# Scheduling changes at the kernel's edges: warm-up matmuls, weight preparation in the first feed-forward's last down projection, the branch merge, and a finer split of the final row group

A Trainium2 kernel in Tile, reviewed for correctness before it was run.

## The reference

~~~python
import jax
import jax.numpy as jnp
from jax import lax
D_MODEL = 1024
BATCH = 1
SEQ = 512
DEPTH = 1
HEAD_DIM = 64
NSA_HEADS = 8
NSA_KV = 2
SWA_HEADS = 8
SWA_KV = 1
CMP_STRIDE = 16
CMP_LEN = 2 * CMP_STRIDE
CMP_HIDDEN = 256
SEL_LEN = 64
SEL_TOPN = 16
SEL_LOCAL = 2
NSA_WINDOW = 512
SWA_WINDOW = 128
Q_BLOCK = 128
D_FF = 2816
ROPE_THETA = 10000.0
RMS_EPS = 1e-6
FFN_HALF = 0.5
NEG_INF = -1e30
FORCE = 1e9
NSA_Q_W = NSA_HEADS * HEAD_DIM
NSA_KV_W = NSA_KV * HEAD_DIM
NSA_GATE_W = 3 * NSA_HEADS
SWA_Q_W = SWA_HEADS * HEAD_DIM
SWA_KV_W = SWA_KV * HEAD_DIM
IN_WIDTHS = (NSA_Q_W, NSA_KV_W, NSA_KV_W, NSA_KV_W, NSA_KV_W, NSA_KV_W, NSA_KV_W, NSA_GATE_W,
             SWA_Q_W, SWA_KV_W, SWA_KV_W, D_MODEL, D_MODEL)
kernel_name = 'hybrid_nsa_swa_sink_macaron'
def _split_points():
    pts, acc = [], 0
    for w in IN_WIDTHS[:-1]:
        acc += w
        pts.append(acc)
    return pts
def _rmsnorm(x, g):
    xf = x.astype(jnp.float32)
    y = xf * lax.rsqrt(jnp.mean(xf * xf, axis=-1, keepdims=True) + RMS_EPS)
    return (y * g.astype(jnp.float32)).astype(x.dtype)
def _swiglu(x, w_gate, w_up, w_down):
    return (jax.nn.silu(x @ w_gate) * (x @ w_up)) @ w_down
def _rope(x, pos):
    half = HEAD_DIM // 2
    inv_freq = ROPE_THETA ** (-jnp.arange(half, dtype=jnp.float32) / half)
    ang = pos.astype(jnp.float32)[..., None] * inv_freq
    cos = jnp.cos(ang)[:, :, None, :]
    sin = jnp.sin(ang)[:, :, None, :]
    xf = x.astype(jnp.float32)
    x1, x2 = xf[..., :half], xf[..., half:]
    return jnp.concatenate([x1 * cos - x2 * sin, x2 * cos + x1 * sin], axis=-1).astype(x.dtype)
def _banded_attention(q, k, v, window, sink):
    B, S, H, D = q.shape
    G = k.shape[2]
    R = H // G
    nb = S // Q_BLOCK
    pad = -(-window // Q_BLOCK) * Q_BLOCK
    L = pad + Q_BLOCK
    kp = jnp.pad(k, ((0, 0), (pad, 0), (0, 0), (0, 0)))
    vp = jnp.pad(v, ((0, 0), (pad, 0), (0, 0), (0, 0)))
    idx = jnp.arange(nb)[:, None] * Q_BLOCK + jnp.arange(L)[None, :]
    kb = kp[:, idx]
    vb = vp[:, idx]
    qb = q.reshape(B, nb, Q_BLOCK, G, R, D)
    s = jnp.einsum('bnqgrd,bnkgd->bngrqk', qb, kb).astype(jnp.float32) * (D ** -0.5)
    qpos = jnp.arange(nb)[:, None] * Q_BLOCK + jnp.arange(Q_BLOCK)[None, :]
    kpos = idx - pad
    diff = qpos[:, :, None] - kpos[:, None, :]
    mask = (diff >= 0) & (diff < window) & (kpos[:, None, :] >= 0)
    s = jnp.where(mask[None, :, None, None], s, NEG_INF)
    if sink is None:
        p = jax.nn.softmax(s, axis=-1)
    else:
        sk = sink.astype(jnp.float32).reshape(G, R)[None, None, :, :, None, None]
        m = jnp.maximum(jnp.max(s, axis=-1, keepdims=True), sk)
        e = jnp.exp(s - m)
        p = e / (jnp.sum(e, axis=-1, keepdims=True) + jnp.exp(sk - m))
    o = jnp.einsum('bngrqk,bnkgd->bnqgrd', p.astype(vb.dtype), vb)
    return o.reshape(B, S, H, D)
def _compress(kv, pe, w1, w2):
    B, S, G, D = kv.shape
    c = kv.reshape(B, S // CMP_STRIDE, CMP_STRIDE, G, D)
    blocks = jnp.concatenate([c[:, :-1], c[:, 1:]], axis=2)
    blocks = blocks + pe[None, None, :, None, :]
    n_cmp = blocks.shape[1]
    flat = blocks.transpose(0, 1, 3, 2, 4).reshape(B, n_cmp, G, CMP_LEN * D)
    return jax.nn.gelu(flat @ w1) @ w2
def _nsa(q, k_cmp, v_cmp, k_slc, v_slc, k_win, v_win, gates, pos, pe_k, wk1, wk2, pe_v, wv1, wv2):
    B, S, H, D = q.shape
    G = NSA_KV
    R = H // G
    scale = D ** -0.5
    n_sel = S // SEL_LEN
    n_top = min(SEL_TOPN, n_sel)
    nb = S // Q_BLOCK
    qg = q.reshape(B, S, G, R, D)
    t = jnp.arange(S)
    kc = _compress(k_cmp, pe_k, wk1, wk2)
    vc = _compress(v_cmp, pe_v, wv1, wv2)
    n_cmp = kc.shape[1]
    kc = _rope(kc, pos[:, CMP_LEN - 1::CMP_STRIDE])
    end = jnp.arange(n_cmp) * CMP_STRIDE + CMP_LEN - 1
    vis = end[None, :] <= t[:, None]
    s = jnp.einsum('bsgrd,bcgd->bgrsc', qg, kc).astype(jnp.float32) * scale
    s = jnp.where(vis, s, NEG_INF)
    p_cmp = jnp.where(vis, jax.nn.softmax(s, axis=-1), 0.0)
    o_cmp = jnp.einsum('bgrsc,bcgd->bsgrd', p_cmp.astype(vc.dtype), vc)
    cs = jnp.arange(n_cmp) * CMP_STRIDE
    ss = jnp.arange(n_sel) * SEL_LEN
    overlap = jnp.clip(jnp.minimum(cs[:, None] + CMP_LEN, ss[None, :] + SEL_LEN)
                       - jnp.maximum(cs[:, None], ss[None, :]), 0, None).astype(jnp.float32) / CMP_LEN
    imp = jnp.einsum('bgrsc,cj->bgsj', p_cmp, overlap)
    blk = jnp.arange(n_sel)[None, :]
    tb = (t // SEL_LEN)[:, None]
    forced = (blk == 0) | ((tb - blk >= 0) & (tb - blk < SEL_LOCAL))
    imp = jnp.where(forced, FORCE, jnp.where(blk > tb, -FORCE, imp))
    _, sel = lax.top_k(imp, n_top)
    kT = k_slc.transpose(0, 2, 1, 3)
    vT = v_slc.transpose(0, 2, 1, 3)
    offs = jnp.arange(SEL_LEN)
    gather = jax.vmap(jax.vmap(lambda a, i: a[i]))
    def one_block(args):
        qb, selb, tq = args
        idx = (selb[..., None] * SEL_LEN + offs).reshape(B, G, Q_BLOCK, n_top * SEL_LEN)
        kb = gather(kT, idx)
        vb = gather(vT, idx)
        sc = jnp.einsum('bqgrd,bgqtd->bgrqt', qb, kb).astype(jnp.float32) * scale
        m = (idx <= tq[None, None, :, None])[:, :, None]
        pr = jax.nn.softmax(jnp.where(m, sc, NEG_INF), axis=-1)
        return jnp.einsum('bgrqt,bgqtd->bqgrd', pr.astype(vb.dtype), vb)
    qs = qg.reshape(B, nb, Q_BLOCK, G, R, D).transpose(1, 0, 2, 3, 4, 5)
    sels = sel.reshape(B, G, nb, Q_BLOCK, n_top).transpose(2, 0, 1, 3, 4)
    tqs = t.reshape(nb, Q_BLOCK)
    o_slc = lax.map(one_block, (qs, sels, tqs))
    o_slc = o_slc.transpose(1, 0, 2, 3, 4, 5).reshape(B, S, G, R, D)
    o_win = _banded_attention(q, k_win, v_win, NSA_WINDOW, None).reshape(B, S, G, R, D)
    g = jax.nn.sigmoid(gates.astype(jnp.float32)).reshape(B, S, 3, G, R, 1)
    o = (g[:, :, 0] * o_cmp.astype(jnp.float32) + g[:, :, 1] * o_slc.astype(jnp.float32)
         + g[:, :, 2] * o_win.astype(jnp.float32))
    return o.astype(q.dtype).reshape(B, S, H * D)
def setup_inputs(seed: int = 0) -> dict:
    key = jax.random.key(seed)
    ks = jax.random.split(key, 24)
    f32 = jnp.float32
    def w(k, shape, fan_in):
        return jax.random.normal(k, shape, f32) * fan_in ** -0.5
    def gain(k, shape):
        return 1.0 + 0.02 * jax.random.normal(k, shape, f32)
    w_in_width = sum(IN_WIDTHS)
    return {
        'x': jax.random.normal(ks[0], (BATCH, SEQ, D_MODEL), f32),
        'positions': jnp.broadcast_to(jnp.arange(SEQ, dtype=jnp.int32), (BATCH, SEQ)),
        'norm_ffn1': gain(ks[1], (DEPTH, D_MODEL)),
        'ffn1_gate': w(ks[2], (DEPTH, D_MODEL, D_FF), D_MODEL),
        'ffn1_up': w(ks[3], (DEPTH, D_MODEL, D_FF), D_MODEL),
        'ffn1_down': w(ks[4], (DEPTH, D_FF, D_MODEL), D_FF),
        'norm_mix': gain(ks[5], (DEPTH, D_MODEL)),
        'w_in': w(ks[6], (DEPTH, D_MODEL, w_in_width), D_MODEL),
        'cmp_pe_k': 0.1 * jax.random.normal(ks[7], (DEPTH, CMP_LEN, HEAD_DIM), f32),
        'cmp_k_w1': w(ks[8], (DEPTH, CMP_LEN * HEAD_DIM, CMP_HIDDEN), CMP_LEN * HEAD_DIM),
        'cmp_k_w2': w(ks[9], (DEPTH, CMP_HIDDEN, HEAD_DIM), CMP_HIDDEN),
        'cmp_pe_v': 0.1 * jax.random.normal(ks[10], (DEPTH, CMP_LEN, HEAD_DIM), f32),
        'cmp_v_w1': w(ks[11], (DEPTH, CMP_LEN * HEAD_DIM, CMP_HIDDEN), CMP_LEN * HEAD_DIM),
        'cmp_v_w2': w(ks[12], (DEPTH, CMP_HIDDEN, HEAD_DIM), CMP_HIDDEN),
        'swa_sinks': jax.random.normal(ks[13], (DEPTH, SWA_HEADS), f32),
        'w_branch_a': w(ks[14], (DEPTH, NSA_Q_W, D_MODEL), NSA_Q_W),
        'w_branch_b': w(ks[15], (DEPTH, SWA_Q_W, D_MODEL), SWA_Q_W),
        'w_out': w(ks[16], (DEPTH, D_MODEL, D_MODEL), D_MODEL),
        'norm_ffn2': gain(ks[17], (DEPTH, D_MODEL)),
        'ffn2_gate': w(ks[18], (DEPTH, D_MODEL, D_FF), D_MODEL),
        'ffn2_up': w(ks[19], (DEPTH, D_MODEL, D_FF), D_MODEL),
        'ffn2_down': w(ks[20], (DEPTH, D_FF, D_MODEL), D_FF),
        'norm_final': gain(ks[21], (D_MODEL,)),
    }
def reference(x, positions, norm_ffn1, ffn1_gate, ffn1_up, ffn1_down, norm_mix, w_in,
              cmp_pe_k, cmp_k_w1, cmp_k_w2, cmp_pe_v, cmp_v_w1, cmp_v_w2, swa_sinks,
              w_branch_a, w_branch_b, w_out, norm_ffn2, ffn2_gate, ffn2_up, ffn2_down, norm_final):
    B, S, _ = x.shape
    pts = _split_points()
    h = x
    for i in range(DEPTH):
        h = h + FFN_HALF * _swiglu(_rmsnorm(h, norm_ffn1[i]), ffn1_gate[i], ffn1_up[i], ffn1_down[i])
        u = _rmsnorm(h, norm_mix[i])
        (nq, kc, vc, ksl, vsl, kwn, vwn, ng, sq, sk, sv, ga, gb) = jnp.split(u @ w_in[i], pts, axis=-1)
        nq = _rope(nq.reshape(B, S, NSA_HEADS, HEAD_DIM), positions)
        kc = kc.reshape(B, S, NSA_KV, HEAD_DIM)
        vc = vc.reshape(B, S, NSA_KV, HEAD_DIM)
        ksl = _rope(ksl.reshape(B, S, NSA_KV, HEAD_DIM), positions)
        vsl = vsl.reshape(B, S, NSA_KV, HEAD_DIM)
        kwn = _rope(kwn.reshape(B, S, NSA_KV, HEAD_DIM), positions)
        vwn = vwn.reshape(B, S, NSA_KV, HEAD_DIM)
        o_a = _nsa(nq, kc, vc, ksl, vsl, kwn, vwn, ng, positions,
                   cmp_pe_k[i], cmp_k_w1[i], cmp_k_w2[i], cmp_pe_v[i], cmp_v_w1[i], cmp_v_w2[i])
        sq = _rope(sq.reshape(B, S, SWA_HEADS, HEAD_DIM), positions)
        sk = _rope(sk.reshape(B, S, SWA_KV, HEAD_DIM), positions)
        sv = sv.reshape(B, S, SWA_KV, HEAD_DIM)
        o_b = _banded_attention(sq, sk, sv, SWA_WINDOW, swa_sinks[i]).reshape(B, S, SWA_Q_W)
        merged = jax.nn.sigmoid(ga) * (o_a @ w_branch_a[i]) + jax.nn.sigmoid(gb) * (o_b @ w_branch_b[i])
        h = h + merged @ w_out[i]
        h = h + FFN_HALF * _swiglu(_rmsnorm(h, norm_ffn2[i]), ffn2_gate[i], ffn2_up[i], ffn2_down[i])
    return _rmsnorm(h, norm_final)
_drawn_inputs = setup_inputs
def setup_inputs(seed=0):
    import zlib
    import numpy as np
    out = dict(_drawn_inputs(seed))
    spreads = {}
    factors = {'norm_ffn1': 6.123,
     'norm_mix': 8.0,
     'cmp_pe_k': 8.0,
     'cmp_pe_v': 21.508,
     'swa_sinks': 64.0,
     'norm_ffn2': 7.318,
     'norm_final': 7.504}
    for name, (base, spread) in spreads.items():
        noise = np.random.default_rng([zlib.crc32(name.encode()), seed]).standard_normal(out[name].shape)
        drawn = base * np.exp(spread * noise) if base else spread * noise
        out[name] = jnp.asarray(drawn.astype(out[name].dtype))
    for name, factor in factors.items():
        out[name] = (out[name] * factor).astype(out[name].dtype)
    return out
~~~

## The kernel before

This version passed the check below.

Parts that the change does not touch are left out, as marked.

~~~python
import math
from contextlib import ExitStack
import concourse.bass as bass
import concourse.tile as tile
from concourse import mybir
from concourse._compat import with_exitstack
F32 = mybir.dt.float32
F32R = mybir.dt.float32r
I32 = mybir.dt.int32
AF = mybir.ActivationFunctionType
OP = mybir.AluOpType
AX = mybir.AxisListType
S = 512
D = 1024
KD = D // 128
DFF = 2816
NF = DFF // 128
EPS = 1e-6
THIRDS = ((0, 8), (8, 16), (16, 22))
WIN = 3992
C_Q, C_KC, C_SLC, C_WIN, C_GATE, C_SQ, C_SK, C_GA, C_GB = 0, 512, 768, 1024, 1280, 1304, 1816, 1944, 2968
BIG = 1e30
GB_EARLY = 1, 3, 5, 7
NEVER = 1e9
STEPS = (1, 0), (5, 0), (2, 0), (1, 1), (5, 1), (2, 1), (6, 0), (6, 1), (3, 0), (3, 1), (4, 0), (4, 1), (7, 0), (7, 1)
LAST_ROWS = 0, 1, 4, 5, 2, 3
LAST_ORDER = 0, 1, 4, 5, 2, 3
TOP = 3e38
PI = 3.1415925
HALF_PI = math.pi / 2
TWO_PI = 2 * math.pi
MAGIC = 1.5 * 2.0 ** 23
# ... lines 33 to 40 left out
WRAP = math.remainder(65536.0, TWO_PI)
TWO_PI_PARTS = parts(TWO_PI)
WRAP_PARTS = parts(WRAP)
def f32(ap):
    return ap.bitcast(F32)
class Weights:
    SLOTS = 4
    AHEAD = 2
    RAW = 4
    def __init__(self, tc, ctx):
        self.nc = tc.nc
        self.raw_pool = ctx.enter_context(tc.tile_pool(name="wraw", bufs=self.RAW))
        pool = ctx.enter_context(tc.tile_pool(name="wring", bufs=1))
        self.hi = pool.tile([128, self.SLOTS, 8, 128], F32R, name="whi")
        self.lo = pool.tile([128, self.SLOTS, 8, 128], F32R, name="wlo")
# ... lines 56 to 68 left out
    def early(self, pool, sums):
# ... lines 70 to 72 left out
        def load(n):
            if n < len(order):
                ap, nk = self.blocks[order[n]]
                raw[n] = [pool.tile([128, nk, 128], F32, name="eraw", bufs=4)]
                nc.sync.dma_start(raw[n][0], ap)
                return
            raw[n] = [pool.tile([128, 8, 128], F32, name="eraw", bufs=4) for _ in range(2)]
            for t, ap in zip(raw[n], sums[n - len(order)][0]):
                nc.sync.dma_start(flat(t), ap)
        def work(n):
            x, y = out[n] = [pool.tile([128, 8, 128], F32R, name=name) for name in ("ehi", "elo")]
# ... lines 84 to 114 left out
    def load(self, n):
        while len(self.raw) <= n and len(self.raw) < len(self.blocks):
# ... lines 117 to 120 left out
            t = self.raw_pool.tile([128, 8, 128], F32, name="raw")
# ... lines 122 to 132 left out
    def split(self, i, k0, k1):
        self.high(i, k0, k1)
        self.low(i, k0, k1, self.nc.vector)
    def prep(self, n):
        while self.prepped <= n and self.prepped < len(self.blocks):
            i = self.prepped
# ... lines 139 to 167 left out
def dram(ap, offset, pattern):
    return bass.AP(tensor=ap.tensor, offset=ap.offset + offset, ap=pattern)
def cols(w, width, r0, nk, c0, n):
    return dram(w, r0 * width + c0, [[width, 128], [128 * width, nk], [1, n]])
ORDER = """
# ... lines 173 to 230 left out
class Schedule:
    SEM = {"pe": 0.2, "act": 0.05, "dve": 0.05, "pool": 0.08, "sp": 2.0, "store": 0.0}
    TO_POOL = 0.1
# ... lines 234 to 293 left out
def layer(ctx, tc, a, out):
    nc = tc.nc
    tensor, scalar, vector, gpsimd = nc.tensor, nc.scalar, nc.vector, nc.gpsimd
    const = ctx.enter_context(tc.tile_pool(name="const", bufs=1))
    main = ctx.enter_context(tc.tile_pool(name="main", bufs=1))
    psum = ctx.enter_context(tc.tile_pool(name="psum", bufs=2, space=bass.MemoryType.PSUM))
    W = Weights(tc, ctx)
    ctx.enter_context(tc.manual_schedule())
    turn = [0]
    def acc(filler=True):
        turn[0] += 1
        return psum.tile([128, 512], F32, name="acc" if filler else ("acc", "o", "s")[turn[0] % 3])
    def tbank(dtype=F32):
        return psum.tile([128, 4, 128], dtype, name="tp")
    def pool(name, bufs=1, side="left"):
        return tc.tile_pool(name=name, bufs=bufs, side=side, reuse_waits="tile")
# ... lines 310 to 321 left out
    def quarter(f0, m, g):
# ... lines 323 to 326 left out
        return dram(a["ffn2_down"], (f0 + 4 * g + j) * 128 * D + k * 512, [[D, 128], [256 * D, 2], [1, 512]])
    def plan_ffn(n, begun=0, rows=()):
        for f0, f1 in THIRDS:
            for f in range(max(f0, begun), f1):
# ... lines 331 to 340 left out
            for d in range(KD):
                W.plan(cols(a[f"ffn{n}_down"], D, f0 * 128, f1 - f0, d * 128, 128), f1 - f0)
    def plan_in(c0, n, early=False):
        for c in range(c0, c0 + n, 128):
            W.plan(cols(a["w_in"], WIN, 0, KD, c, 128), KD, early)
# ... lines 346 to 373 left out
    uh = main.tile([128, KD, S], F32R, name="uh")
    ul = main.tile([128, KD, S], F32R, name="ul")
    G = main.tile([128, 16, S], F32R, name="G")
    sqacc = main.tile([128, S], F32, name="sqacc")
    r_b = main.tile([128, S], F32, name="r_b")
    ident = const.tile([128, 128], F32, name="ident")
    ident_r = const.tile([128, 128], F32R, name="ident_r")
    ones = const.tile([128, 128], F32, name="ones")
    mhalf = const.tile([128, 4], F32, name="mhalf")
    vector.memset(ones, 1.0)
    vector.memset(mhalf, -0.5)
    gpsimd.affine_select(ident, ones, pattern=[[-1, 128]], compare_op=OP.is_equal, fill=0.0, base=0,
                         channel_multiplier=1)
    cols_c = const.tile([128, 68], F32, name="cols_c")
    gains = cols_c[:, 0:32].rearrange("p (n k) -> p n k", n=4)
    pe = cols_c[:, 32:64].rearrange("p (n j) -> p n j", n=2)
    pos = cols_c[:, 64:68]
    cos = const.tile([128, 5, 64], F32, name="cos")
    sin = const.tile([128, 5, 64], F32, name="sin")
    w2 = const.tile([128, 2, 2, 64], F32, name="w2")
    sink = const.tile([128, 2, 8], F32, name="sink")
    mask_n = const.tile([128, 512], F32, name="mask_n")
    mask_s = const.tile([128, 256], F32, name="mask_s")
    mask_c = const.tile([128, 4, 32], F32, name="mask_c")
    seen = const.tile([128, 1], F32, name="seen")
    fold = const.tile([128, 192], F32, name="fold")
    s2, fold_e, fold_o = fold[:, 64:128], fold[:, 64:192], fold[:, 0:128]
    def build_masks():
        gpsimd.memset(mask_n, 0.0)
        gpsimd.affine_select(mask_n, mask_n, pattern=[[-1, 512]], compare_op=OP.is_ge, fill=BIG, base=384,
                             channel_multiplier=1)
        gpsimd.memset(mask_s, 0.0)
        gpsimd.affine_select(mask_s, mask_s, pattern=[[-1, 256]], compare_op=OP.is_ge, fill=BIG, base=128,
                             channel_multiplier=1)
        gpsimd.affine_select(mask_s, mask_s, pattern=[[1, 256]], compare_op=OP.is_gt, fill=BIG, base=0,
                             channel_multiplier=-1)
        gpsimd.memset(mask_c, 0.0)
        gpsimd.affine_select(mask_c, mask_c, pattern=[[128, 4], [-16, 32]], compare_op=OP.is_ge, fill=BIG,
                             base=-31, channel_multiplier=1)
        gpsimd.affine_select(seen, ones[:, :1], pattern=[[0, 1]], compare_op=OP.is_ge, fill=0.0, base=-31,
                             channel_multiplier=1)
        gpsimd.memset(fold, 0.0)
    def rope_tables(p):
        inv = p.tile([128, 32], F32, name="inv")
        nc.scalar.dma_start(inv, dram(a["inv_freq"], 0, [[0, 128], [1, 32]]))
        pc = p.tile([128, 1], I32, name="pc")
# ... lines 420 to 422 left out
        p5 = p.tile([128, 5], F32, name="p5")
        vector.tensor_copy(p5[:, :4], pos)
        vector.tensor_copy(p5[:, 4:5], pc)
        def t(name):
            return p.tile([128, 5, 32], F32, name=name)
# ... lines 428 to 443 left out
        yield
        for part, c in zip(TWO_PI_PARTS, WRAP_PARTS):
            vector.tensor_scalar(m, n, c, None, op0=OP.mult)
            less(m, q, part, m)
# ... lines 448 to 466 left out
    def square(d):
        if d == 0:
            scalar.activation(sqacc, h[:, d], AF.Square)
        else:
            sq = temp.tile([128, S], F32, name="turn_a")
            scalar.activation(sq, h[:, d], AF.Square)
            gpsimd.tensor_tensor(sqacc, sqacc, sq, op=OP.add)
    def norm_col():
        ps = tbank()
        for t in range(4):
            mm(ps[:, 0, t:t + 1], sqacc[:, t * 128:(t + 1) * 128], ones[:, :1], True, True)
        return col_of(ps[:, 0, :4])
    def col_of(sums):
        v = temp.tile([128, 4], F32, name="nv", bufs=1)
        vector.tensor_scalar(v, sums, 1.0 / D, EPS, op0=OP.mult, op1=OP.add)
        y = temp.tile([128, 4], F32, name="ny", bufs=1)
        gpsimd.tensor_tensor(y, v, mhalf, op=OP.pow)
        b = temp.tile([128, 4], F32, name="nb", bufs=1)
        vector.tensor_tensor(b, y, y, op=OP.mult)
        vector.tensor_tensor(b, b, v, op=OP.mult)
        vector.tensor_scalar(b, b, -0.5, 1.5, op0=OP.mult, op1=OP.add)
        col = temp.tile([128, 4], F32, name="rcol", bufs=1)
        vector.tensor_tensor(col, y, b, op=OP.mult)
        return col
    def norm_rows(col):
        dg = sqacc.rearrange("p (t c) -> p t c", t=4)
        for t in range(4):
            vector.tensor_scalar(dg[:, t], ident, col[:, t:t + 1], None, op0=OP.mult)
        ps = tbank()
        for t in range(4):
            mm(ps[:, t], ones, dg[:, t], True, True)
        scalar.copy(r_b, flat(ps))
    def mm3(ps, w, x, n, amid=None):
        (wh, wl), (xh, xl) = w, x
        for k in range(n):
            if amid is not None and k == n * 3 // 4:
                amid()
            mm(ps, wh[:, k], xh(k), k == 0, False)
# ... lines 505 to 508 left out
    def swiglu(pg, pu, j):
        z = temp.tile([128, S], F32, name="z")
        vector.tensor_tensor(z, pg, r_b, op=OP.mult)
        s = temp.tile([128, S], F32, name="s")
        scalar.activation(s, z, AF.Silu)
        t = temp.tile([128, S], F32, name="t")
        vector.tensor_tensor(t, pu, r_b, op=OP.mult)
        g = temp.tile([128, S], F32, name="g")
        vector.tensor_tensor(g, s, t, op=OP.mult)
        split(G[:, j], G[:, 8 + j], g)
    def ffn(after, begun, side, sums, early):
        norm = {}
        def col():
            norm["col"] = col_of(sums)
        def rows():
            norm_rows(norm["col"])
            for j, b in enumerate(begun):
                swiglu(*b, j)
        for third, (f0, f1) in enumerate(THIRDS):
            for f in range(f0 + (len(begun) if f0 == 0 else 0), f1):
                first = f == len(begun)
                pg = acc(False)
                mm3(pg, W.next(), u_in, KD, col if first else None)
                pu = acc(False)
                mm3(pu, W.next(), u_in, KD, rows if first else None)
                swiglu(pg, pu, f - f0)
                next(side, None)
                next(early, None)
            for d in range(KD):
                po = acc(False)
                mm3(po, W.next(), g_in, f1 - f0)
                vector.scalar_tensor_tensor(h[:, d], po, 0.5, h[:, d], op0=OP.mult, op1=OP.add)
                if third < 2 and d in (2, 5):
                    next(early, None)
                if third == 2:
                    after(d)
    hd = tc.dram_tile([KD, 128, S], F32, name="hd")
    with pool("h1") as h_pool, pool("temp1", 2) as temp, pool("tables") as tables, ExitStack() as starting:
        start = starting.enter_context(pool("start"))
        h = h_pool.tile([128, KD, S], F32, name="h")
        x = start.tile([128, 4, D], F32, name="x")
        rows = tables.tile([128, 128], F32, name="rows")
        posi = tables.tile([128, 128], I32, name="posi")
        w_in0 = start.tile([128, KD, 2, 256], F32, name="w_in0")
# ... lines 553 to 555 left out
        for d0, d1 in ((0, 1), (1, 2), (2, 4), (4, 6), (6, 8)):
            nc.sync.dma_start(x[:, :, d0 * 128:d1 * 128],
                              dram(a["x"], d0 * 128, [[D, 128], [128 * D, 4], [1, (d1 - d0) * 128]]))
            for i, n in enumerate(("ffn1_gate", "ffn1_up")):
                if d0 == 0 and i == 0:
                    continue
                nc.sync.dma_start(w_in0[:, d0:d1, i], cols(a[n], DFF, d0 * 128, d1 - d0, 0, 256))
        def load_rest():
            for i, n in enumerate(("norm_mix", "norm_ffn2", "norm_final")):
                nc.sync.dma_start(rows[8 * i + 8:8 * i + 16], dram(a[n], 0, [[128, 8], [1, 128]]))
            for i, n in enumerate(("cmp_pe_k", "cmp_pe_v")):
                nc.sync.dma_start(rows[32 + 16 * i:48 + 16 * i], dram(a[n], 0, [[128, 16], [1, 128]]))
            nc.sync.dma_start(posi[64:68], dram(a["positions"], 0, [[128, 4], [1, 128]]))
            for i, n in enumerate(("cmp_k_w2", "cmp_v_w2")):
                nc.sync.dma_start(w2[:, i], dram(a[n], 0, [[64, 128], [128 * 64, 2], [1, 64]]))
            nc.sync.dma_start(sink[:, 0], dram(a["swa_sinks"], 0, [[0, 128], [1, 8]]))
        def rows_in(n):
            ps = tbank()
            tensor.transpose(ps[:, 0, :n], rows[:n], ident[:n, :n])
            vector.tensor_copy(cols_c[:, :n], ps[:, 0, :n])
        begun = [[acc(False) for _ in range(2)] for _ in range(2)]
        def keep_busy(n):
            for i in range(n):
                tensor.transpose(begun[1][1][:, i % 4 * 128:i % 4 * 128 + 128], ones, ident)
        keep_busy(5)
        rows_in(8)
        keep_busy(2)
        def x_in(d):
            ps = tbank()
            for t in range(4):
                tensor.transpose(ps[:, t], x[:, t, d * 128:(d + 1) * 128], ident)
            g = gains[:, 0, d:d + 1]
            src = w_in0[:, d].rearrange("p m (f c) -> p f m c", f=2)
            hi, lo = (w[:, :, d].rearrange("p (f m) c -> p f m c", f=2) for w in (W.hi, W.lo))
            scalar.activation(uh[:, d], flat(ps), AF.Identity, scale=g)
            scalar.copy(hi, src)
            vector.scalar_tensor_tensor(ul[:, d], flat(ps), g, f32(uh[:, d]), op0=OP.mult, op1=OP.subtract)
            vector.tensor_tensor(lo, src, f32(hi), op=OP.subtract)
            vector.tensor_copy(h[:, d], flat(ps))
        sums0 = tables.tile([128, 4], F32, name="sums0")
        x_sq = start.tile([128, D], F32, name="x_sq")
        def sum_squares(t):
            scalar.activation(x_sq, x[:, t], AF.Square, accum_out=sums0[:, t:t + 1])
        PAIRS = [(f, m) for f in range(2) for m in range(2)]
        def begin(pairs, k, parts=range(3)):
            for n in parts:
                for f, m in pairs:
                    s = 2 * f + m
                    w = (W.hi, W.hi, W.lo)[n][:, s, k]
                    mm(begun[f][m], w, (uh, ul, uh)[n][:, k], k == 0 and n == 0, k == KD - 1 and n == 2)
        x_in(0)
        keep_busy(4)
        begin(PAIRS, 0, (0,))
        x_in(1)
        begin(PAIRS, 0, (1, 2))
        vector.tensor_copy(ident_r, ident)
        for d in range(KD - 2):
            if d:
                begin(PAIRS, d)
            x_in(d + 2)
            if d >= 2:
                sum_squares(d - 2)
        W.load(2)
        load_rest()
        for pairs, d in ((PAIRS[:2], 6), (PAIRS[:2], 7), (PAIRS[2:], 6), (PAIRS[2:], 7)):
            begin(pairs, d)
        def side_work():
            yield
            build_masks()
            yield
            vector.tensor_copy(fold[0:64, 64:128], ident[0:64, 0:64])
            vector.tensor_copy(fold[64:128, 64:128], ident[64:128, 64:128])
            yield
            yield
# ... lines 630 to 635 left out
        def to_mix(d):
            norm_in(d, 1)
            nc.sync.dma_start(hd[d], h[:, d])
        starting.close()
        with pool("stage", 2) as stage:
            ffn(to_mix, begun, side_work(), sums=sums0, early=W.early(stage, sums_of_pairs))
    with ExitStack() as mixing:
        temp = mixing.enter_context(pool("temp2", 2))
        qk = mixing.enter_context(pool("qk"))
        ks_t = qk.tile([128, 2, S], F32R, name="ks_t")
        vs = qk.tile([128, 4, 128], F32R, name="vs")
        kc_t = qk.tile([128, 2, 64], F32R, name="kc_t")
        vc = qk.tile([128, 2, 128], F32R, name="vc")
        gate = qk.tile([128, 4, 24], F32, name="gate")
        nrow = qk.tile([128, 4], F32, name="nrow")
        att_stack = mixing.enter_context(ExitStack())
        kvp = att_stack.enter_context(pool("kv"))
        k_t = kvp.tile([128, 2, 2, 2, S], F32R, name="k_t")
        v = kvp.tile([128, 2, 4, 2, 128], F32R, name="v")
        att = att_stack.enter_context(pool("att", side="right"))
        pbuf = att.tile([128, 3, 4 * S], F32, name="pbuf")
        pts = att.tile([128, 2, 2, S], F32R, name="pts")
        zero = temp.tile([128, S], F32, name="turn_b")
        gpsimd.memset(zero[64:128], 0.0)
        scalar.copy(vc[64:128], zero[64:128, :256].rearrange("p (a c) -> p a c", a=2))
        for i in range(2):
# ... lines 662 to 667 left out
        SQ, NQ = 0, 8
# ... lines 669 to 671 left out
        def kcv_done(t0, ps):
            o = kcv[:, t0].rearrange("p a (two d) -> p a two d", two=2)
            p = heads(ps)[:, 0, :, None, :].to_broadcast([128, 4, 2, 64])
            c = col[:, t0:t0 + 1]
            if t0 % 2:
                vector.tensor_scalar(o, p, c, None, op0=OP.mult)
# ... lines 678 to 680 left out
        kcv_ps = [psum.tile([128, 512], F32, name=n)[:, None, :256] for n in "ooss"]
        for k in range(KD):
            for t in range(4):
                o, ts = kcv_ps[t][:, 0], slice(t * 128, t * 128 + 128)
                mm(o, uh[:, k, ts], hi[:, :, k], k == 0, False)
                mm(o, uh[:, k, ts], lo[:, :, k], False, False)
                mm(o, ul[:, k, ts], hi[:, :, k], False, k == KD - 1)
            if k == 3:
                col = norm_col()
            if k == 6:
                norm_rows(col)
                vector.tensor_scalar(nrow, col, -1.0, None, op0=OP.mult)
                rb = col[:, :, None].to_broadcast([128, 4, 64])
                for table in (cos, sin):
                    vector.tensor_tensor(table[:, :4], table[:, :4], rb, op=OP.mult)
# ... lines 696 to 702 left out
        PREP, FILL, FETCH = -2, 9000, 5.0
        engine = {"dve": vector, "pool": gpsimd}
        fill = [None]
        used, prepped = {}, {}
# ... lines 707 to 713 left out
        def prepare(first, n):
            for half in range(2):
                for i in range(first, first + n):
                    if i in W.stored:
                        if half == 0:
                            prepped[i, 0] = prepped[i, 1] = task(("sp", FETCH), lambda i=i: W.fetch(i),
                                                                 (used.get(i - W.SLOTS),), rank=PREP)
                        continue
                    if i < W.prepped:
                        prepped[i, half] = None
                        continue
                    nk = W.blocks[i][1] // 2
                    k = slice(half * nk, half * nk + nk)
                    us = nk * 128 / 960 + 0.07
                    t = task(("act", us + 0.04), lambda i=i, k=k: W.high(i, k.start, k.stop), (used.get(i - W.SLOTS),),
                             rank=PREP)
                    def low(e, i=i, k=k, half=half):
                        W.low(i, k.start, k.stop, engine[e])
                        if half:
                            W.load(i + W.RAW)
                    x = prepped[i, half] = task(either(us, 0.12), low, (t, *((last_low[0], prepped[i, 0]) if half else ())), rank=PREP)
                    if half:
                        last_low[0] = x
        pos = [W.pos]
        def take_blocks(n):
            first = pos[0]
            pos[0] += n
            prepare(first, n)
            s = first % W.SLOTS
# ... lines 743 to 748 left out
        class Bank:
            def get(self, name, dtype=F32, shape=(128, 512)):
                if not hasattr(self, "ps"):
                    self.ps = psum.tile(list(shape), dtype, name=name)
                return self.ps
        def project(done):
            first, hi, lo = take_blocks(2)
            for t0 in (0, 2):
                b = Bank()
                for t in range(2):
                    ts = slice((t0 + t) * 128, (t0 + t) * 128 + 128)
                    for k in range(0, KD, 2):
                        def emit(t=t, k=k, ts=ts, b=b):
                            ps = b.get("acc").rearrange("p (t c) -> p t c", t=2)
                            for j in (k, k + 1):
                                mm(ps[:, t], uh[:, j, ts], hi[:, :, j], j == 0, False)
# ... lines 765 to 770 left out
        def rope(src, t0, nt, nh):
            n = nt * nh * 64
            o, b = (temp.tile([128, S], F32, name=x)[:, :n].rearrange("p (t a d) -> p t a d", t=nt, a=nh)
# ... lines 774 to 836 left out
        def q_done(slot0, wait=()):
            def done(t0, ps, b, x):
# ... lines 839 to 841 left out
                def high():
                    s.ql = temp.tile([128, 2, 4, 128], F32R, name="ql", bufs=1)
# ... lines 844 to 890 left out
        def compress_in(ix):
            out = []
            for g in range(2):
# ... lines 894 to 902 left out
                def add(bank=bank, s=s):
                    s.full = temp.tile([128, S], F32, name="turn_a").rearrange("p (j b) -> p j b", j=16)
# ... lines 905 to 920 left out
        def compress(ix, r, ins):
# ... lines 922 to 939 left out
            bank = Bank()
            def sums():
                ps = bank.get("tp", F32, (128, 4, 128))
                for c in range(2):
# ... lines 944 to 995 left out
        def gate_early(d):
# ... lines 997 to 1006 left out
            def out():
                z = temp.tile([128, S], F32, name="turn_a")
# ... lines 1009 to 1029 left out
        def nsa_units(g, order=range(4)):
            for i in order:
                o = Bank()
                for ty in (0, 1, 2):
# ... lines 1034 to 1050 left out
                    yield u
        def swa_units(half):
            for i in range(4):
                u = Unit()
# ... lines 1055 to 1077 left out
        def least(u, hs, b):
            if u.ty == 2:
                u.sm = att.tile([128, 4, 32], F32, name="sm", bufs=2)
# ... lines 1081 to 1099 left out
        def invert(u, hs):
            h0 = slice(hs[0], hs[-1] + 1)
            if u.ty == 3:
                vector.tensor_tensor(u.sum[:, h0], u.sum[:, h0], u.e[:, h0], op=OP.add)
# ... lines 1104 to 1118 left out
        def begin(u):
            u.m, u.sum, u.c = (att.tile([128, 4], F32, name=x, bufs=6) for x in ("m", "sum", "c"))
            if u.ty == 3:
                u.e = att.tile([128, 4], F32, name="e", bufs=3)
                u.p = pbuf[:, 0, p_turn[3] * 1024:p_turn[3] * 1024 + 4 * u.n].rearrange("p (a n) -> p a n", a=4)
                p_turn[3] ^= 1
            elif u.ty == 2:
                u.p = att.tile([128, 4, 32], F32, name="pc", bufs=2)
# ... lines 1127 to 1129 left out
        def attend(units):
            s_last = t_last = v_last = None
            for n, u in enumerate(units):
                ring = {2: r_pc, 3: r_pw}.get(u.ty, r_p)
                per = 4 if u.n <= 128 else 2 if u.n <= 256 else 1
                rank = n
                cs = []
                for h0 in range(0, 4, per):
                    hs = list(range(h0, h0 + per))
# ... lines 1139 to 1145 left out
                    after = [s_last, q_ready[u.slot], u.k_ready]
                    if first and u.ty < 2:
                        u.order = nsa_count[0]
                        nsa_count[0] += 1
# ... lines 1150 to 1159 left out
                    if u.ty != 2:
                        x = task({"dve": per * (0.26 + u.n * 0.55e-3),
                                  "pool": per * (0.26 + u.n * (3.4e-3 if u.ty == 3 else 1e-3))},
                                 lambda e, u=u, hs=hs: weigh(u, hs, engine[e]), (x,), rank=rank)
                    cs.append(x)
                w = 32 if u.ty == 2 else 128
                for kb in range(u.nb):
                    b = Bank()
                    p = Turned()
                    def t_emit(u=u, kb=kb, b=b, w=w):
                        ps = b.get("tp", F32, (128, 4, 128))
                        for hd in range(4):
                            tensor.transpose(ps[:w, hd], u.p[:, hd, kb * w:kb * w + w], ident)
                    t_last = task(("pe", 0.45), t_emit, (t_last, *cs), rank=rank, take=[(r_tp, b)],
                                  give=[(ring, u)] if kb == u.nb - 1 else ())
                    if u.ty == 3 and kb == u.nb - 1:
                        swa_turns.append(t_last)
                    def high(b=b, p=p, w=w):
# ... lines 1178 to 1186 left out
                    def value(u=u, kb=kb, p=p):
                        o = u.o.get("o")
                        if u.ty == 2:
                            mm(o, u.v(kb), p.both, False, True)
                            return
                        mm(o, u.v(kb), p.hi, kb == 0 and u.first, False)
                        mm(o, u.v(kb), p.lo, False, kb == u.nb - 1 and u.last)
                    v_last = task(("pe", 0.23 if u.ty == 2 else 0.455), value, (v_last, lo, *u.v_ready), rank=rank,
                                  give=[(r_pt, p)],
                                  take=[(r_o, u.o)] if kb == 0 and u.first else ())
                if not u.last:
                    continue
                t = Turned()
                def up(u=u, t=t):
                    t.up = att.tile([64, 2, 2, 128], F32, name="up")
                    scalar.copy(t.up.rearrange("p a b c -> p (a b c)"), u.o.ps[64:128])
                def add(u=u, t=t):
                    t.o = att.tile([128, 2, 128], F32, name="osum")
# ... lines 1205 to 1216 left out
        plan.follow(ORDER) if ORDER.strip() else plan.run()
        W.pos = pos[0]
        W.prepped = pos[0] + 2
        att_stack.close()
        h_stack = ctx.enter_context(ExitStack())
        h_pool = h_stack.enter_context(pool("h2", side="right"))
        h = h_pool.tile([128, KD, S], F32, name="h")
# ... lines 1224 to 1227 left out
        with pool("merge", 2, side="right") as mp:
            mh, ml = (mp.tile([128, KD, S], F32R, name=n, bufs=1) for n in ("mh", "ml"))
            def load_z(d):
                z = mp.tile([128, S], F32, name="z%d" % (d // KD))
                nc.sync.dma_start(z, zd[d])
                gpsimd.tensor_tensor(z, z, r_b, op=OP.mult)
                return z
            za, zb = load_z(0), None
            for d in range(KD):
                nc.sync.dma_start(h[:, d], hd[d])
                gates_z = [za, zb]
                if d + 1 < KD:
                    za = load_z(d + 1)
                if d not in GB_EARLY:
                    gates_z[1] = mp.tile([128, S], F32, name="z1")
                    ps = acc(False)
                    mm3(ps, W.next(), u_in, KD)
                    vector.tensor_tensor(gates_z[1], ps, r_b, op=OP.mult)
                if d + 1 in GB_EARLY:
                    zb = load_z(KD + d + 1)
                for z, x in zip(gates_z[::-1], (b_in, a_in)):
                    scalar.activation(z, z, AF.Sigmoid)
                    ps = acc(False)
                    mm3(ps.rearrange("p (t c) -> p t c", t=4), W.next(), x, 4)
                    vector.tensor_tensor(z, z, ps, op=OP.mult)
                y, z = gates_z
                gpsimd.tensor_tensor(y, y, z, op=OP.add)
                split(mh[:, d], ml[:, d], y)
            m_in = (lambda k: mh[:, k]), (lambda k: ml[:, k])
            for d in range(KD):
                ps = acc(False)
                mm3(ps, W.next(), m_in, KD)
                vector.tensor_tensor(h[:, d], ps, h[:, d], op=OP.add)
                norm_in(d, 2)
    with pool("temp3", 2) as temp, pool("end") as end:
        o_t = end.tile([128, 4, D], F32, name="o_t")
        g_b = end.tile([128, D], F32, name="g_b")
        nc.sync.dma_start(g_b, dram(a["norm_final"], 0, [[0, 128], [1, D]]))
        base = len(W.blocks) - 6
        left_hi = G.rearrange("p a b -> p (a b)")[:, :7168].rearrange("p (n m c) -> p n m c", n=4, m=7)
        left = {}
        def make_room():
            h_stack.close()
            left["lo"] = lo = h_stack.enter_context(pool("left", side="right")).tile([128, 4, 7, 256], F32R, name="left")
# ... lines 1272 to 1274 left out
        LEFT = {1: 0, 2: 1, 4: 2, 5: 3, 6: 4, 7: 5, 3: 6}
        def gated(pg, pu, j, pairs):
            z = temp.tile([128, S], F32, name="z")
            vector.tensor_tensor(z, pg, r_b, op=OP.mult)
            s = temp.tile([128, S], F32, name="s")
            scalar.activation(s, z, AF.Silu)
            t = temp.tile([128, S], F32, name="t")
            vector.tensor_tensor(t, pu, r_b, op=OP.mult)
            if not pairs:
                g = temp.tile([128, 8, 256], F32, name="g").rearrange("p m c -> p (m c)")[:, :S]
# ... lines 1285 to 1287 left out
            if j % 2 == 0:
                left["g"] = temp.tile([128, 8, 256], F32, name="g")
# ... lines 1290 to 1294 left out
            if j == 7:
                W.prep(W.pos + 3)
            hi, lo = left_hi[:, p], left["lo"][:, p]
            vector.tensor_tensor(g[:, 3], g[:, 7], g[:, 2], op=OP.add)
# ... lines 1299 to 1305 left out
        def down():
            home = {1: "acc", 6: "acc", 7: "acc", 5: "o", 3: "o", 2: "s", 4: "s"}
            gets = {1: ((0, 0, 0.5),), 5: ((0, 1, 0.5), (1, 1, 0.5)), 2: ((0, 0, 0.5),), 6: (), 3: ((0, 1, 0.5),),
                    4: ((1, 0, -0.5),), 7: ()}
            more = {6: ((0, 1),), 7: ((1, 0), (1, 1))}
            banks = {}
            u = temp.tile([128, 2, 512], F32, name="u", bufs=1)
            for m, g in STEPS:
                if g == 0:
                    banks[m] = [psum.tile([128, 512], F32, name=home[m]) for _ in range(2)]
                wh, wl = (w.rearrange("p (a b) c -> p a (b c)", a=2) for w in W.next())
                for t in range(2):
                    ps, c = banks[m][t], slice(t * 128, t * 128 + 128)
                    for q in range(2):
                        ah, al = (x[:, 2 * g + q, LEFT[m], c] for x in (left_hi, left["lo"]))
# ... lines 1321 to 1329 left out
                    for i, k, by in gets[m]:
                        y = o_t[:, 2 * i + t, k * 512:k * 512 + 512]
                        vector.scalar_tensor_tensor(y, ps, by, y, op0=OP.mult, op1=OP.add)
                    for i, k in more.get(m, ()):
                        y = o_t[:, 2 * i + t, k * 512:k * 512 + 512]
                        vector.tensor_tensor(y, y, u[:, t], op=OP.add)
            turn[0] = 0
        def residual(d):
            ps = tbank()
            for t in range(4):
                tensor.transpose(ps[:, t], h[:, d, t * 128:(t + 1) * 128], ident)
            scalar.copy(o_t[:, :, d * 128:(d + 1) * 128], ps)
        def finish():
            for f in range(6):
                if f == 4:
                    W.prep(base + 1)
                    W.load(base + 5)
                if f == 5:
                    for j in (4, 5, 2):
                        W.split(base + j, 0, 8)
                yield
            W.split(base + 3, 0, 8)
            for t in range(4):
                ts = slice(t * 128, t * 128 + 128)
                sums = temp.tile([128, 2], F32, name="sums")
                for half in range(2):
                    cs = slice(half * 512, half * 512 + 512)
                    ps = acc(False)
                    for n, b in enumerate(LAST_ORDER):
                        j = LAST_ROWS[b]
                        wh, wl = (w.rearrange("p k c -> p (k c)")[:, cs] for w in W.place(base + b))
                        mm(ps, G[:, j, ts], wh, n == 0, False)
                        mm(ps, G[:, 8 + j, ts], wh, False, False)
                        mm(ps, G[:, j, ts], wl, False, n == 5)
                    y = o_t[:, t, cs]
                    vector.scalar_tensor_tensor(y, ps, 0.5, y, op0=OP.mult, op1=OP.add)
                    sq = temp.tile([128, 512], F32, name="z")
                    scalar.activation(sq, y, AF.Square, accum_out=sums[:, half:half + 1])
                    if half == 0:
                        first = temp.tile([128, 1], F32, name="first")
                        vector.tensor_scalar(first, sums[:, 0:1], 1.0 / D, EPS, op0=OP.mult, op1=OP.add)
                        gpsimd.tensor_tensor(y, y, g_b[:, cs], op=OP.mult)
                m, p, b, col = (temp.tile([128, 1], F32, name=n) for n in ("fv", "fy", "fb", "fcol"))
                vector.tensor_scalar(m, sums[:, 1:2], 1.0 / D, first, op0=OP.mult, op1=OP.add)
                gpsimd.tensor_tensor(p, m, mhalf[:, 0:1], op=OP.pow)
                vector.scalar_tensor_tensor(b, p, m, p, op0=OP.mult, op1=OP.mult)
                vector.tensor_scalar(b, b, -0.5, 1.5, op0=OP.mult, op1=OP.add)
                vector.tensor_tensor(col, p, b, op=OP.mult)
                o = dram(out, t * 128 * D, [[D, 128], [1, D]])
                scalar.activation(o_t[:, t, 0:512], o_t[:, t, 0:512], AF.Identity, scale=col)
                nc.scalar.dma_start(o[:, 0:512], o_t[:, t, 0:512])
                vector.scalar_tensor_tensor(o_t[:, t, 512:D], o_t[:, t, 512:D], col, g_b[:, 512:D], op0=OP.mult,
                                            op1=OP.mult)
                nc.sync.dma_start(o[:, 512:D], o_t[:, t, 512:D])
        last = finish()
        norm = {}
        def col():
            norm["col"] = norm_col()
        def rows():
            norm_rows(norm["col"])
        for third, (f0, f1) in enumerate(THIRDS):
            for f in range(f0, f1):
                pg = acc(False)
                mm3(pg, W.next(), u_in, KD, col if f == 0 else None)
                pu = acc(False)
                mm3(pu, W.next(), u_in, KD, rows if f == 0 else None)
                if f < 2:
                    for d in range(4 * f, 4 * f + 4):
                        residual(d)
                if f == 1:
                    make_room()
                if third == 2:
                    next(last)
                if third < 2 and f + 1 == f1:
                    W.prep(W.pos + 2)
                gated(pg, pu, f - f0, third < 2)
            if third < 2:
                down()
        for _ in last:
            pass
_INS = ["x", "positions", "norm_ffn1", "ffn1_gate", "ffn1_up", "ffn1_down", "norm_mix", "w_in", "cmp_pe_k",
        "cmp_k_w1", "cmp_k_w2", "cmp_pe_v", "cmp_v_w1", "cmp_v_w2", "swa_sinks", "w_branch_a", "w_branch_b",
        "w_out", "norm_ffn2", "ffn2_gate", "ffn2_up", "ffn2_down", "norm_final"]
_OUT = (1, S, D)
def kernel(**inputs):
# ... lines 1415 to 1421 left out
    for n, v in given.items():
        arrays[f"in_{n}_dram"] = v
        aps[n] = nc.dram_tensor(f"in_{n}_dram", v.shape, mybir.dt.from_np(v.dtype), kind="ExternalInput").ap()
    out = nc.dram_tensor("out_0_dram", _OUT, F32, kind="ExternalOutput").ap()
# ... lines 1426 to 1430 left out
~~~

## The change

The change shortens stalls without altering the mathematics. The tensor engine is kept warm by plain matmuls on `ones`, so warm-up no longer waits for the identity matrix. Weight blocks in the last third of the first feed-forward are split one step earlier, and the merge add moves from the Pool engine to the Vector engine. The last 128 rows of the output end with two 256-column groups in place of one 512-column group, so less work is left after the final matmul.

~~~diff
--- before.py
+++ after.py
@@ -536,8 +536,10 @@
                 next(early, None)
             for d in range(KD):
                 po = acc(False)
                 mm3(po, W.next(), g_in, f1 - f0)
+                if third == 2 and d < KD - 1:
+                    W.prep(W.pos + W.AHEAD)
                 vector.scalar_tensor_tensor(h[:, d], po, 0.5, h[:, d], op0=OP.mult, op1=OP.add)
                 if third < 2 and d in (2, 5):
                     next(early, None)
                 if third == 2:
@@ -575,10 +577,10 @@
             vector.tensor_copy(cols_c[:, :n], ps[:, 0, :n])
         begun = [[acc(False) for _ in range(2)] for _ in range(2)]
         def keep_busy(n):
             for i in range(n):
-                tensor.transpose(begun[1][1][:, i % 4 * 128:i % 4 * 128 + 128], ones, ident)
-        keep_busy(5)
+                mm(begun[1][1][:, i % 4 * 128:i % 4 * 128 + 128], ones, ones, True, True)
+        keep_busy(4)
         rows_in(8)
         keep_busy(2)
         def x_in(d):
             ps = tbank()
@@ -603,9 +605,9 @@
                     s = 2 * f + m
                     w = (W.hi, W.hi, W.lo)[n][:, s, k]
                     mm(begun[f][m], w, (uh, ul, uh)[n][:, k], k == 0 and n == 0, k == KD - 1 and n == 2)
         x_in(0)
-        keep_busy(4)
+        keep_busy(3)
         begin(PAIRS, 0, (0,))
         x_in(1)
         begin(PAIRS, 0, (1, 2))
         vector.tensor_copy(ident_r, ident)
@@ -1250,9 +1252,9 @@
                     ps = acc(False)
                     mm3(ps.rearrange("p (t c) -> p t c", t=4), W.next(), x, 4)
                     vector.tensor_tensor(z, z, ps, op=OP.mult)
                 y, z = gates_z
-                gpsimd.tensor_tensor(y, y, z, op=OP.add)
+                vector.tensor_tensor(y, y, z, op=OP.add)
                 split(mh[:, d], ml[:, d], y)
             m_in = (lambda k: mh[:, k]), (lambda k: ml[:, k])
             for d in range(KD):
                 ps = acc(False)
@@ -1350,12 +1352,14 @@
                 yield
             W.split(base + 3, 0, 8)
             for t in range(4):
                 ts = slice(t * 128, t * 128 + 128)
-                sums = temp.tile([128, 2], F32, name="sums")
-                for half in range(2):
-                    cs = slice(half * 512, half * 512 + 512)
-                    ps = acc(False)
+                sums = temp.tile([128, 3], F32, name="sums")
+                groups = (0, 512, 1024) if t < 3 else (0, 512, 768, 1024)
+                last = len(groups) - 2
+                for half, (c0, c1) in enumerate(zip(groups, groups[1:])):
+                    cs = slice(c0, c1)
+                    ps = acc(False)[:, :c1 - c0]
                     for n, b in enumerate(LAST_ORDER):
                         j = LAST_ROWS[b]
                         wh, wl = (w.rearrange("p k c -> p (k c)")[:, cs] for w in W.place(base + b))
                         mm(ps, G[:, j, ts], wh, n == 0, False)
@@ -1363,25 +1367,33 @@
                         mm(ps, G[:, j, ts], wl, False, n == 5)
                     y = o_t[:, t, cs]
                     vector.scalar_tensor_tensor(y, ps, 0.5, y, op0=OP.mult, op1=OP.add)
                     sq = temp.tile([128, 512], F32, name="z")
-                    scalar.activation(sq, y, AF.Square, accum_out=sums[:, half:half + 1])
-                    if half == 0:
-                        first = temp.tile([128, 1], F32, name="first")
-                        vector.tensor_scalar(first, sums[:, 0:1], 1.0 / D, EPS, op0=OP.mult, op1=OP.add)
+                    scalar.activation(sq[:, :c1 - c0], y, AF.Square, accum_out=sums[:, half:half + 1])
+                    if half < last:
+                        so_far = temp.tile([128, 1], F32, name="first%d" % half)
+                        vector.tensor_scalar(so_far, sums[:, half:half + 1], 1.0 / D, first if half else EPS,
+                                             op0=OP.mult, op1=OP.add)
+                        first = so_far
                         gpsimd.tensor_tensor(y, y, g_b[:, cs], op=OP.mult)
                 m, p, b, col = (temp.tile([128, 1], F32, name=n) for n in ("fv", "fy", "fb", "fcol"))
-                vector.tensor_scalar(m, sums[:, 1:2], 1.0 / D, first, op0=OP.mult, op1=OP.add)
+                vector.tensor_scalar(m, sums[:, last:last + 1], 1.0 / D, first, op0=OP.mult, op1=OP.add)
                 gpsimd.tensor_tensor(p, m, mhalf[:, 0:1], op=OP.pow)
                 vector.scalar_tensor_tensor(b, p, m, p, op0=OP.mult, op1=OP.mult)
                 vector.tensor_scalar(b, b, -0.5, 1.5, op0=OP.mult, op1=OP.add)
                 vector.tensor_tensor(col, p, b, op=OP.mult)
                 o = dram(out, t * 128 * D, [[D, 128], [1, D]])
                 scalar.activation(o_t[:, t, 0:512], o_t[:, t, 0:512], AF.Identity, scale=col)
                 nc.scalar.dma_start(o[:, 0:512], o_t[:, t, 0:512])
-                vector.scalar_tensor_tensor(o_t[:, t, 512:D], o_t[:, t, 512:D], col, g_b[:, 512:D], op0=OP.mult,
+                c0 = groups[last]
+                vector.scalar_tensor_tensor(o_t[:, t, c0:D], o_t[:, t, c0:D], col, g_b[:, c0:D], op0=OP.mult,
                                             op1=OP.mult)
-                nc.sync.dma_start(o[:, 512:D], o_t[:, t, 512:D])
+                if c0 > 512:
+                    nc.sync.dma_start(o[:, c0:D], o_t[:, t, c0:D])
+                    vector.tensor_scalar(o_t[:, t, 512:c0], o_t[:, t, 512:c0], col, None, op0=OP.mult)
+                    nc.sync.dma_start(o[:, 512:c0], o_t[:, t, 512:c0])
+                else:
+                    nc.sync.dma_start(o[:, 512:D], o_t[:, t, 512:D])
         last = finish()
         norm = {}
         def col():
             norm["col"] = norm_col()
~~~

## The check

The check is the build for the chip, then a run in the instruction-level simulator with its race detector on. The run must end, and the outputs must be finite and agree with the reference within bounds. The ways it can end:

A. it passes
B. a data race: two accesses to the same memory (SBUF, PSUM or DRAM) that nothing orders, a PSUM bank conflict among them
C. a semaphore race: a wait that different increments can meet, or an increment or clear that is not ordered with a wait and can change what the wait sees
D. deadlock or hang: instructions wait on each other for ever, whether the build finds the cycle, the simulator stops, or the run times out
E. NaN or inf turns up in an output or on the way
F. wrong values: finite, but they differ from the reference by more than the check allows
G. a read of memory that was never written or still holds another tile's data, or an access out of bounds
H. the build refuses the kernel: no space, an operand or instruction that the hardware rules do not allow, or a check of the builder such as low-precision accumulation
I. the chip stops the program with an error

## The review, before the run

**Weight ring in `ffn` (least trusted, because the body of `prep` and `next` is not shown).**
- The new call is `W.prep(W.pos + W.AHEAD)`, placed after `mm3(po, W.next(), ...)`. If block n was just consumed, `W.pos` is n+1 and the call prepares up to n+3.
- With `SLOTS = 4`, block n+3 uses the slot of block n-1. The matmuls of n-1 are already emitted, so the overwrite is an ordinary write-after-read that Tile orders.
- The kernel that passed already makes the same call at `W.prep(W.pos + 2)`, and a deeper one at `W.prep(W.pos + 3)` in `gated`.
- The end state matters because the mixing phase tests `if i < W.prepped`. Let N be the first block after the first feed-forward. At d=6 `W.pos` is N-1, so the call prepares through N+1. If `next` prepares `AHEAD` blocks past the one it returns, as `W.prepped = pos[0] + 2` suggests, the `next()` of d=7 reached N+1 before the change too.
- The guard `d < KD - 1` stops the call from going further, so `W.prepped` still ends at N+2. The fixed `ORDER` therefore sees the same tasks.
- No `next(early, None)` runs in the down loop of third 2, so no stored block moves across its store.
- Raw loads now precede `nc.sync.dma_start(hd[d], h[:, d])` in the SP queue. They wait on splits emitted before them, so no cycle forms.

**Warm-up matmuls.**
- `mm(begun[1][1][...], ones, ones, True, True)` writes 128 fp32 columns of one bank. `norm_rows` already uses `ones` as fp32 weights through the same helper.
- `ones` is written by `vector.memset` first. `ident` is still needed by `rows_in`, and Tile orders that read.
- The bank's real group starts with `k == 0 and n == 0`, a start flag over all 512 columns. As the Trainium skill's PSUM page says, that clears the written bits and overwrites, so the 128.0 values do not leak into the sums.
- No warm-up call falls inside that group: `keep_busy(3)` comes before `begin(PAIRS, 0, (0,))`.

**Merge add.**
- `vector.tensor_tensor(y, y, z)` has two SBUF inputs, both starting at partition 0. Its operands come from Vector multiplies, and `split` reads the result afterwards.
- The `z0` and `z1` slots are still released by tracked readers.

**Final rows.**
- For t<3 the groups are 0:512 and 512:1024, `last` is 1 and `c0` is 512. The old path is unchanged.
- For t=3 the groups are 0:512, 512:768 and 768:1024, and `last` is 2. Groups 0 and 1 get the gain from Pool.
- Group 2 gets `col` and gain from `scalar_tensor_tensor`. Columns 512:768 get `col` from the new `tensor_scalar`, and columns 0:512 from the activation. Every column gets gain and `col` once.
- The mean square is s0/D+EPS, then s1/D+first0, then s2/D+first1. `first if half else EPS` never reads an unset `first`.
- Column 2 of `sums` is written only at t=3 and read only there.
- `last` is local to the generator `finish`, so the outer `last = finish()` is unaffected.
- The Square reads y before Pool overwrites it in place, and Tile tracks that dependency. The output DMAs cover disjoint columns.
- The weight slice `[:, cs]` stays within 8*128 = 1024. `acc(False)[:, :256]` stays within one bank. The extra group takes one more turn of the three two-buffer tags, which is still six banks.

**Space.**
- The visible tiles at the end total about 206 KiB per partition: main 68, const 9.7, weights 48, `end` 20, `left` 28, and `temp3` 32.5.
- The Trainium skill's SBUF page gives about 208 KiB usable. The extra tag `first1` costs 64 bytes with two buffers, and `sums` stays within its 32-byte padding. Hidden small tiles could narrow the margin, but an overflow by 64 bytes is unlikely.

**Numerics.** The only differences are in the last 128 rows: the grouping of a sum of squares and, in columns 512:768, the order of the gain and `col` products, both at fp32 rounding level.

Chances: A 93%, B 1.5%, C 0.5%, D 1%, E 0.5%, F 1%, G 1%, H 1.3%, I 0.2%.

Forecast: A

## The result

The version passed the check. It also gave the right result on a Trainium2 chip.

## Which parts matter

Each of these was run through the same check:

- the change without its part at lines 540 to 540 (from `vector.scalar_tensor_tensor(h[:, d], po, 0.5, h[:, d], op0=OP.mult, op`) of the kernel before: passed the check
- the change without its part at lines 579 to 580 (from `tensor.transpose(begun[1][1][:, i % 4 * 128:i % 4 * 128 + 128], ones, `) of the kernel before: passed the check
- the change without its part at lines 1367 to 1383 (from `scalar.activation(sq, y, AF.Square, accum_out=sums[:, half:half + 1])`) of the kernel before: was refused by the build ("AssertionError: activation free size mismatch: AP[0] has 512 elements per partition, AP[1] has 256 elements per partition /   line 1431, in kernel: layer(tc, aps, out) /   line 1412, in layer: for _ in last:")

## Why

The version passed the check and gave the right result on a Trainium2 chip. Of the riskiest places, the last row group is the one the runs with parts left out say most about.

**Last row group.** For t = 3 `groups` is `(0, 512, 768, 1024)`, so the loop makes groups of 512, 256 and 256 columns. Every width in the loop must follow `c1 - c0`: the bank slice `acc(False)[:, :c1 - c0]`, the weight slice through `cs`, and the Square output `sq[:, :c1 - c0]`.

The run with the part at lines 1367 to 1383 put back decides this. There `sq` is again the whole 512-column tile while `y` has 256 columns, and the build answers "activation free size mismatch: AP[0] has 512 elements per partition, AP[1] has 256 elements per partition". The new grouping therefore cannot stand without the new Square line.

The old tail would also have been wrong in value had it been accepted. Its `sums[:, 1:2]` leaves out the third partial sum. The gain would still have been right: its `if half == 0` gives it to columns 0:512 on Pool, and its final `512:D` to the rest. The build stopped first, so that is not run.

In the new tail each column gets gain and `col` once:
- Columns 0:512 get gain on Pool and `col` from the activation.
- Columns 512:768 get gain on Pool and `col` from the new `vector.tensor_scalar`.
- Columns 768:1024 get both in `scalar_tensor_tensor`.

The mean square chains through `first if half else EPS`, so EPS enters once and `first` is set before it is read. The three output DMAs cover disjoint columns, and each is emitted after the write to its columns. Had `first` been dropped for the second group, the sum of the first 512 columns would have been lost (not run).

**Warm-up matmuls.** They write into `begun[1][1]`, a bank that later holds a real sum. They are all emitted before `begin(PAIRS, 0, (0,))`, whose matmul starts with `k == 0 and n == 0`. That start clears the bank's written bits and overwrites, so the value 128 from `ones` times `ones` does not survive. On the chip, a `keep_busy` between `begin(PAIRS, 0, (0,))` and `begin(PAIRS, 0, (1, 2))` would have lost the whole open sum: each start clears the written bits of the whole bank, so the next real matmul adds onto 128 in the columns of the last warm-up matmul and overwrites the others (not run). The run with the transposes and `keep_busy(5)` put back also passed, so the check accepts either form.

**Weight ring.** After block n is consumed, `W.prep(W.pos + W.AHEAD)` prepares through n+3, because the loop is `while self.prepped <= n`. With `SLOTS = 4` that block takes the slot of n-1, whose matmuls are already emitted. Two blocks deeper would be n+5, in the slot of n+1, which has not been read; that would put wrong weights under its matmuls (not run). The guard `d < KD - 1` omits the call on the last block. The run without the call passed too, so it is not needed to pass the check.

**Merge add.** `vector.tensor_tensor(y, y, z, op=OP.add)` keeps operands and position and changes only the engine. The tracked reads and writes order it before `split`.

**Not settled.** The bodies of `next` and most of `prep` are not printed, so the exact value of `W.prepped` on entry to the mixing phase is inferred. No run isolates the merge add, `keep_busy(3)` or the deeper slips named above. Nothing shown says whether any part saves time.

## On a chip

The chip run gave the right result, so correctness is not left open for the run that was made. Whether the warm-up matmuls help is a timing question that no result here answers: the Trainium skill's page "TensorE: Matmul & The Clock Gate" says the array's clock is released by recent activity in a free-running window, so the effect can differ from run to run.

## The review in hindsight

The forecast of a pass was right. The step that decided it was the column account of the final rows: it listed the groups for t < 3 and t = 3, followed the three partial sums, and concluded "Every column gets gain and `col` once". The start-flag argument for the warm-up bank was the other needed step, and it also placed every `keep_busy` call before the real group.

There is one real gap. The review checked the widths of the weight slice and of the PSUM slice, but never the output of the Square activation. That is the line where the run with a part put back was refused, 512 elements against 256. The new text has `sq[:, :c1 - c0]`, so the gap did no harm.

The ring was named as the least trusted place. The full change, with that call in, passed, as did the run without it, so the caution was not borne out, though part of the reasoning there had to rest on lines that are not printed.

## What to carry to other kernels

When a loop's fixed group width becomes variable, list every operand that carries the width, including scratch outputs that nobody reads; one left at the old size was refused by the build here. Then account for each column: which operation applies each factor, and which partial sum it enters. When throwaway matmuls share a PSUM bank with a real sum, check that all of them come before the matmul that starts the sum, and that this matmul has its start flag set.
